# A change to a kernel

A Trainium2 kernel in Tile. Each change is traced through the code before it is run; then its result is given, and at the end why.

## The inputs

From the reference program:

~~~python
D_MODEL = 1024
BATCH = 1
SEQ = 256
DEPTH = 1
ATT_Q_HEADS = 8
ATT_KV_HEADS = 2
ATT_HEAD_DIM = 64
WINDOW = 128
ATT_BLOCK = 128
GLA_HEADS = 4
GLA_DK = 64
GLA_DV = 128
GLA_GATE_RANK = 16
GLA_GATE_NORMALIZER = 16.0
GLA_CHUNK = 64
N_EXPERTS = 32
TOP_K = 4
D_EXPERT = 1024
SWIGLU_LIMIT = 7.0
SWIGLU_ALPHA = 1.702
MOE_BLOCK = 128
NORM_EPS = 1e-6
ATT_WIDTH = ATT_Q_HEADS * ATT_HEAD_DIM
ATT_KV_WIDTH = ATT_KV_HEADS * ATT_HEAD_DIM
GLA_K_WIDTH = GLA_HEADS * GLA_DK
GLA_V_WIDTH = GLA_HEADS * GLA_DV
MIX_WIDTH = ATT_WIDTH + GLA_V_WIDTH
IN_SPLITS = (ATT_WIDTH, ATT_KV_WIDTH, ATT_KV_WIDTH, GLA_K_WIDTH, GLA_K_WIDTH, GLA_V_WIDTH, GLA_V_WIDTH, GLA_GATE_RANK)
IN_WIDTH = 2 * ATT_WIDTH + 2 * ATT_KV_WIDTH + 2 * GLA_K_WIDTH + 2 * GLA_V_WIDTH + GLA_GATE_RANK - ATT_WIDTH
D_FF = 2816
A_HEADS = 8
A_HEAD_DIM = 64
A_WIDTH = A_HEADS * A_HEAD_DIM
MOBA_BLOCK = 256
MOBA_TOPK = 3
Q_CHUNK = 64
G_GROUPS = 8
G_CHUNK = 128
G_WIDTH = 512
G_GROUP_DIM = G_WIDTH // G_GROUPS
def setup_inputs(seed=0):
    out = dict(first_inputs(seed))
    for name, value in second_inputs(seed + 1).items():
        if name != "x":
            out[name + "_2"] = value
    return out
def setup_inputs(seed=0):
    import zlib
    import numpy as np
    out = dict(_drawn_inputs(seed))
    spreads = {}
    factors = {'g_post_mix': 4.626,
     'g_post_ffn': 8.0,
     'g_gla_norm': 2.715,
     'sinks': 4.359,
     'b_router': 3.606,
     'b_mlp1': 7.807,
     'b_mlp2': 8.0,
     'ffn1_norm_2': 2.792,
     'mix_norm_2': 2.812,
     'gmlp_ln_g_2': 8.0,
     'gmlp_ln_b_2': 45.82,
     'gmlp_b_s_2': 3.798,
     'b_gate_2': 8.0,
     'ffn2_norm_2': 3.149}
    for name, (base, spread) in spreads.items():
        noise = np.random.default_rng([zlib.crc32(name.encode()), seed]).standard_normal(out[name].shape)
        drawn = base * np.exp(spread * noise) if base else spread * noise
        out[name] = __import__('jax').numpy.asarray(drawn.astype(out[name].dtype))
    for name, factor in factors.items():
        out[name] = (out[name] * factor).astype(out[name].dtype)
    return out
~~~

## The kernel

This version passes the check below. Parts that the changes do not touch are left out, as marked.

~~~python
from contextlib import ExitStack
import numpy as np
import concourse.bass as bass
import concourse.tile as tile
from concourse import mybir
from concourse.bass import ds
from concourse._compat import with_exitstack
F32 = mybir.dt.float32
F32R = mybir.dt.float32r
BF16 = mybir.dt.bfloat16
I32 = mybir.dt.int32
U32 = mybir.dt.uint32
AF = mybir.ActivationFunctionType
OP = mybir.AluOpType
# ... lines 15 to 40 left out
def body(ctx: ExitStack, tc: tile.TileContext, I, out, dbg=None, n_experts=NE):
# ... lines 42 to 46 left out
    const = ctx.enter_context(tc.tile_pool(name="const", bufs=1))
# ... lines 48 to 61 left out
    FC = S4.enter_context(tc.tile_pool(name="first", bufs=1, side="right"))
# ... lines 63 to 66 left out
    def acc(name):
        return psA.tile([128, 512], F32, name=name, tag="acc")
    def wps(name):
        if len(banks) == 1:
            return banks["w"].tile([128, 512], F32, name=name, tag="w")
        tags = banks["tags"]
        tags.append(tags.pop(0))
        return banks["w"].tile([128, 512], F32, name=name, tag=tags[-1], bufs=1)
# ... lines 75 to 85 left out
    def load_more():
        while state["loaded"] < len(chunks) and slots:
            i = state["loaded"]
            s = slots.pop(0)
            if i >= s[2]:
                continue
# ... lines 92 to 97 left out
            for _ in range(small_at.get(i, 0)):
                if small:
                    nc.sync.dma_start(*small.pop(0))
    def raw(key):
        return tiles[where[key]]
    def done(key):
        slots.append(slot_of[where[key]])
        load_more()
# ... lines 106 to 116 left out
    def add_ada(i, k):
        add(("ada", i, k), (flat(2048), w_ada[k * 128:(k + 1) * 128, i * 2048:(i + 1) * 2048]))
# ... lines 119 to 204 left out
    ones = const.tile([128, 128], F32, name="ones")
# ... lines 206 to 208 left out
    nc.vector.memset(ones, 1.0)
    nc.vector.memset(avg, 1.0 / D)
    pat = [[1, 128]]
    nc.gpsimd.affine_select(ident, ones, pat, OP.is_equal, 0.0, base=0, channel_multiplier=-1)
    nc.gpsimd.affine_select(upper, ones, pat, OP.is_ge, 0.0, base=0, channel_multiplier=-1)
# ... lines 214 to 241 left out
    def iota(name, n, base, mult=0, dtype=F32):
# ... lines 243 to 253 left out
    def split(pool, src, shape, name, tag, bufs, hi_view=None):
        hi = pool.tile(shape, F32R, name=name + "h", tag=tag + "h", bufs=bufs)
        lo = pool.tile(shape, F32R, name=name + "l", tag=tag + "l", bufs=bufs)
        nc.scalar.activation(hi, src, AF.Copy)
        nc.vector.tensor_tensor(lo, src, hi.bitcast(F32), op=OP.subtract)
        return hi, lo
    def mm3(ps, wl, xl, nk, first=True, k0=0):
        (wh, wo), (xh, xo) = wl, xl
        for k in range(nk):
            for a, b in ((wh(k), xh[:, k0 + k, :]), (wh(k), xo[:, k0 + k, :]), (wo(k), xh[:, k0 + k, :])):
                nc.tensor.matmul(ps, a, b, start=first, stop=False, skip_group_check=True)
                first = False
# ... lines 266 to 280 left out
    def rsqrt_of(pool, ss, n, scale):
# ... lines 282 to 284 left out
        nc.scalar.activation(y, ss, AF.Sqrt, scale=scale, bias=eps_t[:, 0:1])
        nc.vector.tensor_scalar(v, ss, scale, EPS, op0=OP.mult, op1=OP.add)
# ... lines 287 to 295 left out
    class Rstd:
# ... lines 297 to 299 left out
        def add(self, c, square):
# ... lines 301 to 303 left out
            nc.tensor.matmul(self.p[32 * g:32 * g + 32, :T], avg, square, start=(c < 4), stop=(c >= 4),
                             tile_position=(0, 32 * g), skip_group_check=True)
# ... lines 306 to 326 left out
        def rows_sb(self):
            rs = self.pool.tile([128, T], F32, name="rs", tag="rs", bufs=1)
            nc.scalar.activation(rs, self.rows(), AF.Copy)
            return rs
    def down3(banks, w, xh, xl, first):
        wh, wl = w
        for c in range(KD):
            o = banks[c // 2][:, (c % 2) * 256:(c % 2) * 256 + 256]
            cs = slice(c * 128, (c + 1) * 128)
            f = first and c % 2 == 0
# ... lines 337 to 342 left out
    class Units:
# ... lines 344 to 349 left out
        def high_to(self, n):
            while self.highs < min(n, len(self.items)):
# ... lines 352 to 356 left out
                else:
                    both = self.pool.tile([128, 2048], F32R, name="u", tag=f"{self.tag}{self.highs % self.bufs}", bufs=1)
                    hi, self.low_of[self.highs] = both[:, 0:1024], both[:, 1024:2048]
                nc.scalar.activation(hi if spec is None else spec(hi), view(raw(key)), AF.Copy)
                self.got[self.highs] = hi
                self.highs += 1
        def emit_to(self, n):
            while self.lows < min(n, len(self.items)):
# ... lines 365 to 372 left out
                nc.vector.tensor_tensor(vl, view(raw(key)), vh.bitcast(F32), op=OP.subtract)
                self.got[self.lows] = (hi, lo)
                self.lows += 1
                if last:
                    done(key)
        def get(self, i):
            self.high_to(i + 1 + self.ahead + self.high)
            self.emit_to(i + 1 + self.ahead)
            return self.got.pop(i)
# ... lines 382 to 404 left out
    class Normed:
# ... lines 406 to 410 left out
        def high(self, c0, c1, x=None):
            for c in range(c0, c1):
                nc.scalar.activation(self.hi[:, c, :], self.x[:, c, :] if x is None else x[:, c - c0, :], AF.Copy,
                                     scale=self.gain(c))
# ... lines 415 to 424 left out
    class Pipe:
        def __init__(self):
            self.steps = []
        def start(self, g):
            if next(g, self) is not self:
                self.steps.append(g)
        def tick(self):
            self.steps = [g for g in self.steps if next(g, self) is not self]
        def drain(self):
            while self.steps:
                self.tick()
    class Attention:
        def __init__(self, pool, bank, qT, kT, v, mask, scale, sink, hi, lo):
            self.pool, self.bank, self.qT, self.kT, self.v, self.mask = pool, bank, qT, kT, v, mask
            self.scale, self.sink, self.hi, self.lo = scale, sink, hi, lo
        def step(self, i):
# ... lines 441 to 458 left out
            if self.sink is None:
                nc.vector.scalar_tensor_tensor(nm, m, -1.0, self.scale[:, :, None].to_broadcast([128, 2, 2]),
# ... lines 461 to 466 left out
            yield
            if self.sink is not None:
                nc.scalar.activation(es, es, AF.Exp)
            for h, b, sl in parts:
                nc.scalar.activation(S[:, h, sl], ps[h][:, sl], AF.Exp, bias=nm[:, b, h:h + 1],
                                     scale=0.125 if self.scale is None else self.scale[:, b:b + 1],
                                     accum_out=l[:, b, h:h + 1])
            yield
            if self.sink is not None:
                nc.vector.tensor_tensor(l, l, es, op=OP.add)
            nc.vector.reciprocal(rl, l)
            yield
            for h, b, sl in parts:
                nc.scalar.activation(S[:, h, sl], S[:, h, sl], AF.Copy, scale=rl[:, b, h:h + 1])
            yield
            PT = pool.tile([128, 2, 3, 128], F32, name="PT", tag="PT", bufs=1)
            for h in range(2):
                pt = wps("ptp")
                for s in range(3):
                    transpose(pt[:, s * 128:(s + 1) * 128], S[:, h, s * 128:(s + 1) * 128])
                nc.scalar.activation(PT[:, h], pt[:, :384].rearrange("p (s q) -> p s q", s=3), AF.Copy)
            yield
            po = self.bank("pvo")
            for b in range(2):
                for s in range(2):
                    o = po[64 * s:64 * s + 64, :]
                    v = self.v(i, s, b)
                    if b == 0:
                        nc.tensor.matmul(o[:, 0:256], v, PT[:, s, 0:2, :], start=True, stop=False, skip_group_check=True)
                    else:
                        nc.tensor.matmul(o[:, 128:256], v, PT[:, s, 2, :], start=False, stop=True,
                                         skip_group_check=True)
            yield
            nc.scalar.activation(self.hi[:, i, :], po[:, :T], AF.Copy)
            nc.vector.tensor_tensor(self.lo[:, i, :], po[:, :T], self.hi[:, i, :].bitcast(F32), op=OP.subtract)
    def gain_row(dst, i):
        for q in range(2):
            p = wps("gp")
            for c in range(4):
                nc.tensor.matmul(p[:, c * 128:(c + 1) * 128], gs[:, i, 4 * q + c:4 * q + c + 1].to_broadcast([128, 128]),
                                 ident, start=(c == 0), stop=(c == 3), skip_group_check=True)
            yield
            nc.scalar.activation(dst[q], p, AF.Copy)
    modT = const.tile([128, 48], F32, name="modT")
    vT = const.tile([128, 128], F32, name="vT")
    gs = const.tile([128, 4, 8], F32, name="gs")
    lbias = const.tile([128, NE], F32, name="lbias")
    xT = xpool.tile([128, KD, T], F32, name="xT", tag="xb")
    def whole(j):
        return lambda t: t.rearrange("p (k n) -> p k n", n=256)[:, :, j * 128:(j + 1) * 128]
    def k128(t):
        return t.rearrange("p (k n) -> p k n", n=128)
    def k264(t):
        return t.rearrange("p (k s n) -> p k s n", s=2, n=64)
    with ExitStack() as ph:
        P = ph.enter_context(tc.tile_pool(name="pre", bufs=1, side="right"))
        pipe = Pipe()
        mixh = P.tile([128, 8, T], F32R, name="mixh")
        mixl = P.tile([128, 8, T], F32R, name="mixl")
        S0 = ph.enter_context(ExitStack())
        h1h = h1.tile([128, KD, T], F32R, name="h1h")
        h1l = h1.tile([128, KD, T], F32R, name="h1l")
        sq = E.tile([128, KD, T], F32, name="sq")
        p = acc("cp")
        nc.tensor.transpose(p[:, 0:32], cvec, ident[0:32, 0:32])
        cT = P.tile([128, 8], F32, name="cT")
        nc.vector.tensor_copy(cT, p[:, 0:8])
        ce = P.tile([128, 8], F32, name="ce")
        nc.scalar.activation(ce, cT, AF.Sigmoid)
        cpad = P.tile([128, KD, 32], F32, name="cpad")
        nc.vector.memset(cpad, 0.0)
        nc.vector.tensor_tensor(cpad[:, :, 0], cT, ce, op=OP.mult)
        ps = [wps("xp") for _ in range(4)]
        for b in range(2):
            for c in range(KD):
                transpose(ps[c // 2][:, (c % 2) * 256 + b * 128:(c % 2) * 256 + b * 128 + 128],
                          x_tok[:, b, c * 128:(c + 1) * 128])
        for q in range(4):
            v = ps[q].rearrange("p (a t) -> p a t", a=2)
# ... lines 546 to 551 stand in the diff
            p = modp[i]
            for k in ks:
                w = raw(("ada", i, k))
                for g in range(4):
                    nc.tensor.matmul(p[32 * g:32 * g + 32, :], cpad[:, k, :], w[:, g * 512:(g + 1) * 512],
                                     start=(k == 0), stop=(k == KD - 1), tile_position=(0, 32 * g))
                done(("ada", i, k))
        def modulated(i):
            ms = P.tile([128, 512], F32, name="ms", tag="ms", bufs=1)
            nc.vector.tensor_copy(ms, modp.pop(i))
            yield
            pt = wps("modt")
            for b in range(4):
                transpose(pt[:, b * 128:(b + 1) * 128], ms[:, b * 128:(b + 1) * 128])
            yield
            r0 = row["b_ada"] + 16 * i
            nc.vector.tensor_tensor(modT[:, 16 * i:16 * i + 16].rearrange("p (g b) -> p b g", g=4),
                                    pt.rearrange("p (b g r) -> p b g r", b=4, g=4)[:, :, :, 0],
                                    vT[:, r0:r0 + 16].rearrange("p (g b) -> p b g", g=4), op=OP.add)
        U = Units(Y, 3, 2)
        def k264(t):
            return t.rearrange("p (k s n) -> p k s n", s=2, n=64)
        for j in range(2):
            for a in range(2):
                U.plan(("q", j), (lambda a: lambda t: t.rearrange("p (k s h n) -> p k s h n", s=2, h=2, n=64)[:, :, :, a, :])(a),
                       a == 1, k264)
        for j in (2, 4, 3, 5, 6, 7, 8):
            for a in range(2):
                U.plan(("in", j), whole(a), a == 1, k128)
        st = Rstd(E, acc)
        modulate(0, range(0, 2))
        for c in range(KD):
            st.add(c, sq[:, c, :])
        st.part_out()
        modulate(0, range(2, 3))
        st.tokens()
        modulate(0, range(3, 4))
        rs = st.rows()
        xn = sq
        for c in range(0, KD, 2):
            nc.vector.tensor_tensor(xn[:, c:c + 2, :], xT[:, c:c + 2, :], rs[:, None, :].to_broadcast([128, 2, T]),
                                    op=OP.mult)
        slots.append((xpool, "xb", state["moe_start"]))
        load_more()
        p = acc("vp")
        transpose(p[:, 0:128], vecs)
        nc.vector.tensor_copy(vT, p[:, 0:128])
        modulate(0, range(4, KD))
        U.high_to(2)
        pipe.start(modulated(0))
        pipe.drain()
        dump("mod0", modT[:, 0:16])
        nc.vector.scalar_tensor_tensor(gs[:, 0, :], modT[:, 8:16], 1.0, vT[:, 0:8], op0=OP.add, op1=OP.mult)
        ts = {}
        for c in range(KD + 1):
            if c < KD:
                t = ts[c] = E.tile([128, T], F32, name="nt", tag="nt", bufs=3)
                if c % 2:
                    nc.scalar.activation(t, xn[:, c, :], AF.Identity, scale=gs[:, 0, c:c + 1], bias=modT[:, c:c + 1])
                else:
                    nc.vector.tensor_scalar(t, xn[:, c, :], gs[:, 0, c:c + 1], modT[:, c:c + 1], op0=OP.mult, op1=OP.add)
                nc.scalar.activation(h1h[:, c, :], t, AF.Copy)
            if c in (1, 6):
                U.emit_to(c // 6 + 1)
            if c:
                nc.vector.tensor_tensor(h1l[:, c - 1, :], ts.pop(c - 1), h1h[:, c - 1, :].bitcast(F32), op=OP.subtract)
        S2.close()
        Z = S0.enter_context(tc.tile_pool(name="att", bufs=1, side="right"))
        qT = P.tile([128, 4, T], F32, name="qT", tag="qT")
        kT = P.tile([128, T], F32, name="kT", tag="kT")
        gqT = P.tile([128, 2, T], F32, name="gqT", tag="gqT")
        gkT = P.tile([128, 2, T], F32, name="gkT", tag="gkT")
        av = P.tile([128, 2, 128], F32, name="av", tag="av")
        gv = P.tile([128, 2, 512], F32, name="gv", tag="gv")
        sgT = P.tile([128, 4, T], F32, name="sgT", tag="sgT")
        sinks = sink_b.rearrange("p (s i) -> p i s", s=2)
        bps = wps
        A = Attention(Z, acc, qT, lambda i: kT, lambda i, s, b: av[:, b, 64 * s:64 * s + 64], mask1_b, None,
                      lambda i: sinks[:, i, :], mixh[:, 0:4, :], mixl[:, 0:4, :])
# ... lines 631 to 636 left out
        def logit_shift():
            p = bps("lb")
            for k in range(KD):
                nc.tensor.matmul(p[:, 0:NE], modT[:, 24 + k:25 + k].to_broadcast([128, 128]), w_rt[:, k, :],
                                 start=(k == 0), stop=(k == KD - 1))
            yield
            nc.vector.tensor_tensor(lbias, p[:, 0:NE], rout_b, op=OP.add)
# ... lines 644 to 675 left out
        def gla_gate():
            pg = bps("gap")
            for k in range(0, KD, 4):
                for j, h in enumerate((h1h, h1l)):
                    for g in range(4):
                        nc.tensor.matmul(pg[32 * g:32 * g + 32, :T], w_ga[:, k + g, :],
                                         h[:, k + g, :].bitcast(F32),
                                         start=(k + j == 0), stop=(k + j == 5), tile_position=(0, 32 * g),
# ... lines 684 to 745 left out
        def gla_keys(j):
# ... lines 747 to 752 left out
            nc.scalar.activation(late["kdt"][:, :, j, :], pk[:, :256].rearrange("p (b c) -> p b c", b=2), AF.Copy)
# ... lines 754 to 760 left out
                                     gv[r, n // 2, j * 256:(j + 1) * 256], start=(j == 0), stop=False,
                                     skip_group_check=True)
                yield
                for s in range(2):
                    d = slice(64 * s, 64 * s + 64)
                    for j in range(2):
                        o = sts[d, n, j, s * 128:(s + 1) * 128]
                        pv = pkv[d, j * 256 + s * 128:j * 256 + (s + 1) * 128]
                        if n == 0:
                            nc.vector.tensor_copy(o, pv)
                        else:
                            nc.vector.scalar_tensor_tensor(o, sts[d, n - 1, j, s * 128:(s + 1) * 128],
                                                           dec[d, 4 * j + n:4 * j + n + 1], pv, op0=OP.mult, op1=OP.add)
        def gla_out():
            o_sb = late["o"] = P.tile([128, 2, 4, 128], F32, name="o_sb", tag="qT")
            for b in range(2):
                po = bps("po")
                for h in range(4):
                    nc.tensor.matmul(po[:, h * 128:(h + 1) * 128], AT[:, h, b, :], gv[:, b, h * 128:(h + 1) * 128],
                                     start=(h == 0), stop=False, skip_group_check=True)
                for j in range(2):
                    for c in range(2):
                        n = 2 * b + c
                        if n == 0:
                            continue
                        nc.tensor.matmul(po[64 * c:64 * c + 64, j * 256:(j + 1) * 256], qe[:, j, n * 64:(n + 1) * 64],
                                         sts[:, n - 1, j, :], start=False, stop=False, skip_group_check=True)
                yield
                nc.scalar.activation(o_sb[:, b], po.rearrange("p (h v) -> p h v", h=4), AF.Copy)
                scr = Z.tile([128, 4, 128], F32, name="scr", tag="gexp", bufs=2)
                nc.scalar.activation(scr, po.rearrange("p (h v) -> p h v", h=4), AF.Square, scale=128.0 ** -0.5)
                nc.vector.tensor_reduce(ss[:, b * 4:b * 4 + 4], scr, axis=AX.X, op=OP.add)
            nc.vector.tensor_scalar(ss, ss, EPS, None, op0=OP.add)
            r = rsqrt(Z, ss, 8, "gr")
            for h in range(4):
                for b in range(2):
                    nc.vector.scalar_tensor_tensor(o_sb[:, b, h, :], o_sb[:, b, h, :], r[:, b * 4 + h:b * 4 + h + 1],
                                                   glan_b, op0=OP.mult, op1=OP.mult)
                if h % 2 == 0:
                    yield
        def gla_end(h):
            pt = bps("ot")
            for b in range(2):
                transpose(pt[:, b * 128:(b + 1) * 128], late["o"][:, b, h, :])
            yield
            of = Z.tile([128, T], F32, name="of", tag=("ks", "kd", "qs", "bT")[h])
            nc.vector.scalar_tensor_tensor(of, pt[:, :T], 0.5, sgT[:, h, :], op0=OP.mult, op1=OP.mult)
            nc.scalar.activation(mixh[:, 4 + h, :], of, AF.Copy)
            yield
            nc.vector.tensor_tensor(mixl[:, 4 + h, :], of, mixh[:, 4 + h, :].bitcast(F32), op=OP.subtract)
        gs1 = []
        def gain_rows():
            nc.vector.tensor_tensor(gs[:, 1, :], modT[:, 16:24], vT[:, 8:16], op=OP.mult)
            yield
            gs1.extend(P.tile([128, 512], F32, name="gs1", tag=t) for t in ("gqT", "gkT"))
            yield from gain_row(gs1, 1)
        def gains():
            nc.vector.scalar_tensor_tensor(gs[:, 2, :], modT[:, 32:40], 1.0, vT[:, 16:24], op0=OP.add, op1=OP.mult)
            nc.vector.tensor_tensor(gs[:, 3, :], modT[:, 40:48], vT[:, 24:32], op=OP.mult)
            nc.vector.tensor_tensor(w_rt, w_rt, gs[:, 2, :][:, :, None].to_broadcast([128, KD, NE]), op=OP.mult)
            yield
        def both(*steps):
            for g in steps:
                yield from g
        start = {
            0: [first_biases],
            1: [gla_gate],
            5: [lambda: A.step(0)],
            7: [lambda: A.step(1)],
            9: [lambda: A.step(2), gla_scale],
            11: [lambda: A.step(3)],
            12: [lambda: gla_keys(0)],
            13: [lambda: gla_keys(1), lambda: gla_scores(0)],
            14: [lambda: gla_scores(1)],
            15: [lambda: gla_scores(2), gla_states],
            16: [lambda: gla_scores(3)],
            17: [gla_out],
        }
        modulations = {3: 1, 5: 2, 7: 2, 9: 2, 11: 2, 13: 2, 15: 2, 17: 3}
        left = [(i, k) for i in (1, 2) for k in range(KD)]
# ... lines 841 to 849 stand in the diff
            mm3(ps[:, :T], pair(w), (h1h, h1l), KD)
            pipe.tick()
            z = ps[:, :T]
            if u < 4:
                nc.scalar.activation(qT[:, u, :], z, AF.Copy)
            elif u == 4:
                nc.scalar.activation(kT, z, AF.Copy)
            elif u == 5 or 10 <= u < 14:
                tmp = Y.tile([128, T], F32, name="vtmp", tag="vtmp", bufs=2)
                nc.scalar.activation(tmp, z, AF.Copy)
                pipe.start(later(to_tok(tmp, av if u == 5 else gv[:, :, (u - 10) * 128:(u - 9) * 128])))
            elif u < 8:
                nc.scalar.activation(gkT[:, u - 6, :], z, AF.Copy)
            elif u < 10:
                nc.scalar.activation(gqT[:, u - 8, :], z, AF.Copy, scale=0.125)
            else:
                i = u - 14
                nc.scalar.activation(sgT[:, i, :], z, AF.Tanh, scale=0.5)
                nc.vector.scalar_tensor_tensor(sgT[:, i, :], sgT[:, i, :], 1.0, z, op0=OP.add, op1=OP.mult)
            for g in start.get(u, ()):
                pipe.start(g())
            modulate_some(modulations.get(u, 0))
        S1.close()
        more_slots(rst, "ringb", NB, state["moe_end"])
        Y = rst.enter_context(tc.tile_pool(name="ringc", bufs=1))
        U = Units(Y, NC, 1, tag="ringc")
        for j in range(4):
            rows2(U, ("out", j))
        pipe.tick()
        parts = ((0, 0), (1, 0), (0, 1), (1, 1))
        y_ps = [acc("y") for _ in parts]
        def out_k(k, w, n):
            b, h = parts[n]
            t, cs = slice(b * 128, (b + 1) * 128), slice(h * 512, (h + 1) * 512)
            for i, (x, v) in enumerate(((mixh, w[0]), (mixl, w[0]), (mixh, w[1]))):
                nc.tensor.matmul(y_ps[n], x[:, k, t], v[:, cs], start=(k + i == 0), stop=(k + i == 9),
                                 skip_group_check=True)
        for k in range(6):
            if k == 4:
                pipe.drain()
                S0.close()
                more_slots(rst, "ringd", ND, state["moe_end"])
                dump("mixT", mixh.bitcast(F32))
                load_table(AF.Sqrt)
            w = U.get(k)
            for n in range(4):
                out_k(k, w, n)
            pipe.tick()
# ... lines 898 to 903 stand in the diff
            b, h = parts[n]
            sq = P.tile([128, 512], F32, name="sq1", tag="ms", bufs=1)
            nc.scalar.activation(sq, x, AF.Square, accum_out=ssum[:, i, h, b:b + 1])
        def gained(n):
            nc.vector.tensor_tensor(ys[n], y_ps[n], gs1[parts[n][1]], op=OP.mult)
        for n, (b, h) in enumerate(parts):
            for k in (6, 7):
                out_k(k, w[k - 6], n)
            squares(0, y_ps[n], n)
            if n == 3:
                r = token_rstd(P, 0)
            else:
                gained(n)
        slots.extend((Y, f"ringc{i}", state["moe_end"]) for i in range(NC))
        load_more()
        for n, (b, h) in enumerate(parts):
            xv = x_tok[:, b, h * 512:(h + 1) * 512]
            if n == 2:
                gained(3)
            nc.vector.scalar_tensor_tensor(xv, ys[n], r[:, b:b + 1], xv, op0=OP.mult, op1=OP.add)
            squares(1, xv, n)
    S4.close()
    def vcol(name):
        return lambda c: vT[:, row[name] + c:row[name] + c + 1]
    order = {}
    seq1, seq2 = [], []
    def plan_block():
        def reg(name):
            order[name] = len(U.items)
        def plan_ffn(n, seq):
            for f in range(NF):
                seq.append(("gu", f))
                if f == 2:
                    seq.append(("d", 0))
                if f > 1 and (n == 1 or f < NF - 2):
                    seq.append(("d", f - 1))
            seq.extend(("d", f) for f in range(NF - 1 if n == 1 else NF - 3, NF))
            for kind, f in seq:
                p, a = divmod(f, 2)
                if kind == "gu":
                    for s in ("g", "u"):
                        reg((s, n, f))
                        U.plan((s, n, p), whole(a), a == 1, k128)
                else:
                    reg(("d", n, f))
                    U.plan(("d", n, p), (lambda a: lambda t: t[:, a * 1024:(a + 1) * 1024])(a), a == 1)
        plan_ffn(1, seq1)
        for s, js in (("in2", IN2), ("gate", range(8))):
            for j in js:
                for a in range(2):
                    reg((s, j, a))
                    U.plan((s, j), whole(a), a == 1, k128)
        for j in range(2):
            for a in range(2):
                for s in ("ba", "bg"):
                    reg((s, j, a))
                    U.plan((s, j), (lambda a: lambda t: t.rearrange("p (k n) -> p k n", n=512)[:, :, a * 256:(a + 1) * 256])(a),
                           a == 1, lambda t: t.rearrange("p (k n) -> p k n", n=256))
        for j in range(4):
            for a in range(2):
                reg(("out2", j, a))
                U.plan(("out2", j), whole(a), a == 1, k128)
        plan_ffn(2, seq2)
    def swiglu(F, n, xn, seq, down, each=None, y=None):
        sp = {}
        gups = {}
        st = Stats(B, acc) if y is None else Rstd(B, acc, y)
        known = 1 if y is None else 2
        rs = None
        def act(f, halves=((0, 2),)):
            gu = F.tile([128, 2, T], F32, name="gu", tag="gu", bufs=2)
            s = F.tile([128, T], F32, name="fs", tag="fs", bufs=2)
            for a0, a1 in halves:
                p = gups[f][a0][:, a0 * T:a1 * T].rearrange("p (a t) -> p a t", t=T)
                nc.vector.tensor_tensor(gu[:, a0:a1, :], p,
                                        rs[:, None, :].to_broadcast([128, a1 - a0, T]), op=OP.mult)
                if a0 == 0:
                    nc.scalar.activation(s, gu[:, 0, :], AF.Sigmoid)
                    nc.vector.tensor_tensor(s, gu[:, 0, :], s, op=OP.mult)
                if a1 == 1:
                    yield
# ... lines 985 to 987 left out
        for kind, f in seq:
            if kind == "gu":
                last = f == NF - 1
                gups[f] = [acc("gu") if y is not None and f < 2 else wps("gu")] * 2
                if last:
                    gups[f] = gups[f][0], wps("gu")
                mm3(gups[f][0][:, 0:T], pair(U.get(order[("g", n, f)])), xn.pair, KD)
# ... lines 995 to 1005 left out
                mm3(gups[f][1][:, T:2 * T], pair(U.get(order[("u", n, f)])), xn.pair, KD, first=last)
# ... lines 1007 to 1014 left out
    def ffn1(x, xn, x_out, gain, y):
        dps = []
        def down(f, sp):
            if not dps:
                dps.extend(acc("dn") for _ in range(4))
            down3(dps, U.get(order[("d", 1, f)]), *sp, f == 0)
# ... lines 1021 to 1032 left out
    with ExitStack() as ph:
# ... lines 1034 to 1046 left out
        def gather_rows(sel, w, between=None):
            ps = []
            for q in range(2):
                p = wps("xrp")
                if q == 0:
# ... lines 1052 to 1059 left out
                    first = p
                else:
                    for n, pn in ((0, p), (1, first)):
# ... lines 1063 to 1067 left out
                    ps += [p, first]
            return ps
        def gather_out(ps, w):
            xr = []
            for q in range(2):
                xr.append(P.tile([128, 512], F32, name="xr", tag="yl" if q else "yh", bufs=1))
                nc.scalar.activation(xr[q][0:w, :], ps[1 + q][0:w, :], AF.Copy, scale=ps[0][0:w, :])
            return ps[1:], xr
        def gather_half(ps, q, w, xgs):
# ... lines 1077 to 1079 left out
            for i, xg in enumerate(xgs):
                for c in range(4):
                    k = 4 * q + c
                    at = p[:, c * w + i * CAP:c * w + (i + 1) * CAP]
                    if c < 2:
                        nc.scalar.activation(xg[:, k, :], at, AF.Identity, scale=gs[:, 2, k:k + 1],
                                             bias=modT[:, 24 + k:25 + k])
                    elif c == 2:
# ... lines 1088 to 1093 left out
        def gather_few(sel, w, xg):
# ... lines 1095 to 1099 left out
            p = wps("xrp")
            for b in range(2):
                for x in (x_hi, x_lo):
                    for g in range(n):
                        nc.tensor.matmul(p[w * g:w * g + w, 0:m], ys[:, b], x[:, b, g * m:(g + 1) * m].bitcast(F32),
                                         start=(b == 0 and x is x_hi), stop=(b == 1 and x is x_lo),
                                         skip_group_check=True, tile_position=(0, w * g))
            xr = P.tile([128, 512], F32, name="xr", tag="yh", bufs=1)
            nc.scalar.activation(xr[:, 0:m], p[:, 0:m], AF.Copy)
            m //= 128
            qs = [p, wps("xrt")]
# ... lines 1111 to 1113 left out
            for c in range(m):
# ... lines 1115 to 1120 left out
                else:
                    for g in range(n):
                        k = m * g + c
                        nc.scalar.activation(xg[:, k, :], at[:, g], AF.Identity, scale=gs[:, 2, k:k + 1],
# ... lines 1125 to 1135 left out
        nc.gpsimd.affine_select(strict, ones, pat, OP.is_gt, 0.0, base=0, channel_multiplier=-1)
# ... lines 1137 to 1139 left out
        pts = [acc("ht") for _ in range(4)]
# ... lines 1141 to 1144 left out
        pl = wps("pl")
        for h in range(2):
# ... lines 1147 to 1150 left out
            nc.scalar.activation(x1[:, 4 * h:4 * h + 2, :], pts[2 * h].rearrange("p (a t) -> p a t", a=2), AF.Copy)
# ... lines 1152 to 1154 left out
        for c in range(KD):
            g = c % 4
            nc.tensor.matmul(pl[32 * g:32 * g + 32, :T], w_rt[:, c, :], x1[:, c, :], start=(c < 4), stop=(c >= 4),
                             tile_position=(0, 32 * g), skip_group_check=True)
        lpart = P.tile([128, T], F32, name="lpart", tag="og")
        nc.scalar.activation(lpart, pl[:, :T], AF.Copy)
        pl = wps("pl2")
# ... lines 1162 to 1165 left out
        o_ps = [acc("moe_o") for _ in range(4)]
        for p in o_ps:
            nc.tensor.matmul(p, oh3[96:128, 0:1].to_broadcast([32, 128]), b13[96:128, 0:512], start=True, stop=False,
                             skip_group_check=True, tile_position=(96, 0))
# ... lines 1170 to 1172 left out
        def up_start(us, w, e):
            for u, i, c in blocks(us, w):
                nc.tensor.matmul(u, oh3[:, e:e + 1].to_broadcast([128, w]), b13[:, i * 512:(i + 1) * 512], start=True,
                                 stop=False, skip_group_check=True, tile_position=(0, c))
# ... lines 1177 to 1182 left out
        for h in range(2):
            for b in range(2):
                cs = slice(h * 512, (h + 1) * 512)
                nc.scalar.activation(x_hi[:, b, cs], x_tok[:, b, cs], AF.Copy)
# ... lines 1187 to 1203 left out
        for b in range(2):
            with nc.allow_low_precision(reason="zeros and ones"):
                nc.vector.tensor_reduce(M[:, b, :], oh[:, b].rearrange("p k e -> p e k"), axis=AX.X, op=OP.add)
        pp = wps("pp")
# ... lines 1208 to 1250 left out
        def slots_of(e, sel, w, pm):
            for b in range(2):
                for c in range(128 // w):
                    nc.tensor.matmul(pm[w * c:w * c + w, 0:2], sel[:, b, :].bitcast(F32), gt2[:, b, e, :],
                                     start=(b == 0), stop=(b == 1), skip_group_check=True, tile_position=(0, w * c))
# ... lines 1256 to 1258 left out
        def glu(us, a_sb, rs=(0,)):
            for r in rs:
# ... lines 1261 to 1266 left out
                nc.scalar.activation(s, g, AF.Sigmoid, scale=1.702)
# ... lines 1268 to 1270 left out
        def turn(a_sb, rs, aT, pt):
            for r in rs:
                for h in range(2):
                    transpose(pt[:, (2 * r + h) * 128:(2 * r + h + 1) * 128], a_sb[:, r, h * 128:(h + 1) * 128])
                nc.scalar.activation(aT[:, r * 256:(r + 1) * 256], pt[:, r * 256:(r + 1) * 256], AF.Copy)
        def down_q(yp, w, wt, q, aT, part=None):
# ... lines 1277 to 1279 left out
            for h in range(2):
                a = aT[:, (2 * r + h) * 128 + c * w:(2 * r + h) * 128 + (c + 1) * w]
                for d in range(n):
                    o = h * D + d * m
                    if part is not None:
                        if o // 512 != part:
                            continue
                        o %= 512
                    nc.tensor.matmul(yp[w * d:w * d + w, 0:m], a, wt[:, o:o + m],
                                     start=(q + h == 0), stop=(q + h == 4), skip_group_check=True,
                                     tile_position=(0, w * d))
        def rows_out(yp, w, tg):
# ... lines 1292 to 1294 left out
            nc.scalar.activation(yh, yp[:, 0:m], AF.Copy, scale=tg[:, 1:2])
# ... lines 1296 to 1300 left out
        def spread(rows, w, sg, by_bank=False):
            n = 128 // w
            for g in range(n // 2):
# ... lines 1304 to 1308 left out
                for y, b, dh in steps:
                    p = slice(w * dh, w * dh + w)
                    nc.tensor.matmul(o_part(b, dh, n), sg[p, b * 128:(b + 1) * 128], y[p, :], start=False,
                                     stop=False, skip_group_check=True, tile_position=(w * dh, 0))
# ... lines 1313 to 1317 left out
        def next_slots(e, q, done):
            nc.vector.tensor_scalar(q[:, :, e:e + 1], q[:, :, e:e + 1], -float(done), None, op0=OP.add)
            sel = select(lambda b: q[:, b, e:e + 1][:, :, None], 1, MORE, "selx", 1)[:, :, 0]
            pm = wps("pm")
# ... lines 1322 to 1324 left out
        def further(e, ax):
# ... lines 1326 to 1335 left out
            us = [wps("v")]
            up_start(us, MORE, e)
            for k in range(KD):
                for u, i, c in blocks(us, MORE):
                    nc.tensor.matmul(u, xgx[:, k, :], load(("m1", e, k), i), start=False, stop=(k == KD - 1),
                                     skip_group_check=True, tile_position=(0, c))
            glu(us, ax)
            aTx = P.tile([128, 256], F32, name="aTx", tag="s", bufs=1)
            turn(ax, (0,), aTx, wps("apt"))
            yp = wps("yp")
# ... lines 1346 to 1359 left out
        for e in range(n_experts):
# ... lines 1361 to 1366 left out
            def up(i, ks, us=us, xg=xg, e=e, j=j):
                for k in ks:
                    for u, n, c in blocks(us, CAP)[2 * i:2 * i + 2]:
                        nc.tensor.matmul(u, xg[j][:, k, :], raw(("m1", e, k))[:, n * 512:(n + 1) * 512],
                                         start=False, stop=(k == KD - 1), skip_group_check=True, tile_position=(0, c))
# ... lines 1372 to 1378 left out
            def up_more(ks, e=e):
                vs = [wps("v")]
                if 0 in ks:
                    up_start(vs, MORE, e)
                for k in ks:
                    for u, n, c in blocks(vs, MORE):
                        nc.tensor.matmul(u, xgx[:, k, :], raw(("m1", e, k))[:, n * 512:(n + 1) * 512], start=(k == 4),
                                         stop=(k % 4 == 3), skip_group_check=True, tile_position=(0, c))
                return vs[0]
            vx = P.tile([128, 512], F32, name="vx", tag="aT", bufs=1)
            with tc.If(more > 0):
                next_slots(e, q1, CAP)
                nc.scalar.activation(vx, up_more(range(4)), AF.Copy)
            done(("m1", e, 0))
            for k in range(1, 4):
                up(0, (k,))
                up(1, (k,))
                done(("m1", e, k))
# ... lines 1397 to 1409 left out
            if e == n_experts - 1:
                for k in range(4, KD):
                    up(0, (k,))
                    up(1, (k,))
                    done(("m1", e, k))
# ... lines 1415 to 1418 left out
            else:
# ... lines 1420 to 1425 left out
                for k in range(4, KD):
                    up(1, (k,))
                    done(("m1", e, k))
            if e == min(BIAS_AT, n_experts - 1):
# ... lines 1430 to 1432 left out
                pt = wps("gtp")
                for b in range(2):
                    transpose(pt[:, b * 128:(b + 1) * 128], gd[:, b].rearrange("p g e -> p (g e)"))
                nc.scalar.activation(gT, pt[:, :T], AF.Copy)
                dump("gT", gT[0:32, :])
                for g in range(2):
                    if g:
                        between()
                    for b in range(2):
                        for q in (g, g + 2):
                            r = slice(32 * q, 32 * q + 32)
                            nc.tensor.matmul(o_part(b, q, 4), gT[r, b * 128:(b + 1) * 128], b2[r, :], start=False,
                                             stop=False, skip_group_check=True, tile_position=(32 * q, 0))
# ... lines 1446 to 1450 left out
            pt = wps("apt")
# ... lines 1452 to 1457 left out
            with tc.If(more > 0):
                aTx = P.tile([128, 256], F32, name="aTx", tag="s", bufs=1)
                turn(ax, (0,), aTx, wps("apt"))
                yx = wps("yp")
                for q in range(4):
                    down_q(yx, MORE, raw(("m2", e, q)), q, aTx)
            banks["tags"] = tags
            yp = wps("yp")
            for q in range(4):
                down_q(yp, CAP, raw(("m2", e, q)), q, aT)
                done(("m2", e, q))
# ... lines 1469 to 1491 left out
        pts = [wps("x2t").rearrange("p (a t) -> p a t", a=2) for _ in range(4)]
# ... lines 1493 to 1521 left out
        for q in range(4):
# ... lines 1523 to 1525 left out
            else:
                nc.scalar.activation(x, pts[q], AF.Copy)
# ... lines 1528 to 1543 left out
    pipe = Pipe()
    with ExitStack() as mx:
# ... lines 1546 to 1570 left out
        def turned(src, dst, scale=None):
            for a in range(2):
                pt = acc("tt2")
# ... lines 1574 to 1577 left out
                if scale is None:
                    nc.scalar.activation(d, pt[:, :256].rearrange("p (b c) -> p b c", b=2), AF.Copy)
                else:
                    for b in range(2):
                        nc.scalar.activation(d[:, b, :], pt[:, b * 128:(b + 1) * 128], AF.Copy, scale=scale[:, b:b + 1])
        def gelu2(ps, rs, dst, j):
# ... lines 1584 to 1589 left out
            nc.scalar.activation(t, t, AF.Tanh, scale=0.7978845608028654 * 0.044715)
# ... lines 1591 to 1596 left out
        def values2(ps, dst):
            d = W3.tile([128, 2, T], F32, name="vt2", tag="vt2", bufs=1)
            nc.scalar.activation(d, ps, AF.Copy)
            yield
            yield from turned(d, dst, st.r.y)
        def spatial_weights(ws, wT):
            for q in range(2):
                pt = acc("wst")
                for g in range(4):
                    transpose(pt[:, g * 128:(g + 1) * 128], ws[:, q * 4 + g, :])
                nc.scalar.activation(wT[:, q * 4:q * 4 + 4, :], pt.rearrange("p (g i) -> p g i", g=4), AF.Copy)
# ... lines 1608 to 1626 left out
        def spatial(i):
            pm = acc("mx")
# ... lines 1629 to 1640 left out
            nc.scalar.activation(gmh[:, i, :], t, AF.Copy)
            yield
            nc.vector.tensor_tensor(gml[:, i, :], t, gmh[:, i, :].bitcast(F32), op=OP.subtract)
        st = Stats(B, acc)
        rs = None
        held = []
        for n, j in enumerate(IN2):
            ps = wps("z2")
            for a in range(2):
                mm3(ps[:, a * T:(a + 1) * T], pair(U.get(order[("in2", j, a)])), xn.pair, KD, first=(a == 0))
                pipe.tick()
# ... lines 1652 to 1655 left out
                elif 2 * n + a == 1:
# ... lines 1657 to 1659 left out
                elif 2 * n + a == 2:
# ... lines 1661 to 1665 left out
            while rs is not None and held:
                k, z = held.pop(0)
                i = 2 * (k % 2)
                if k < 2:
                    nc.scalar.activation(q2[:, i:i + 2, :], z, AF.Copy)
                elif k < 4:
                    nc.vector.tensor_tensor(k2[:, i:i + 2, :], z, rs[:, None, :].to_broadcast([128, 2, T]), op=OP.mult)
                elif k < 6:
                    pipe.start(values2(z, v2[:, :, i * 128:(i + 2) * 128]))
                else:
                    pipe.start(gelu2(z, rs, None if k < 8 else vg[:, :, i * 128:(i + 2) * 128], i))
            if n == 4:
                pipe.start(spatial_weights(ws, wT))
            if n == NORM_AT:
                pipe.start(layer_norm())
        A = Attention(W3, acc, q2, lambda i: k2[:, i, :], lambda i, s, b: v2[:, b, 128 * i + 64 * s:128 * i + 64 * s + 64],
                      mask2_b, y8, None, ath, atl)
        for j in range(8):
            ps = wps("gt")
            for a in range(2):
                mm3(ps[:, a * T:(a + 1) * T], pair(U.get(order[("gate", j, a)])), xn.pair, KD, first=(a == 0))
                pipe.tick()
                c = 2 * j + a
                if c < 4:
                    pipe.start(spatial(c))
                if c in (2, 5, 8, 11):
                    pipe.start(A.step(c // 3))
# ... lines 1693 to 1695 left out
            for a in range(2):
                nc.scalar.activation(g[:, a, :], g[:, a, :], AF.Tanh, scale=0.5, bias=hb[:, 2 * j + a:2 * j + a + 1])
        pipe.drain()
# ... lines 1699 to 1705 left out
        def merged(c, ps):
# ... lines 1707 to 1710 left out
            nc.scalar.activation(mgh[:, c, :], g[:, 0, :], AF.Copy)
            yield
            nc.vector.tensor_tensor(mgl[:, c, :], g[:, 0, :], mgh[:, c, :].bitcast(F32), op=OP.subtract)
        for j in range(2):
            for a in range(2):
                ua, ug = (U.get(order[(s, j, a)]) for s in ("ba", "bg"))
                for o in range(2):
                    ps = wps("br")
                    mm3(ps[:, 0:T], pair(ua, 256, o * 128), (ath, atl), 4)
                    mm3(ps[:, T:2 * T], pair(ug, 256, o * 128), (gmh, gml), 4, first=False)
                    pipe.tick()
                    pipe.start(merged(j * 4 + a * 2 + o, ps))
        pipe.drain()
        x4 = xpool.tile([128, KD, T], F32, name="x4", tag="xb")
        xn = Normed(B, x4, vcol("ffn2_norm_2"))
        for j in range(4):
            for a in range(2):
                c = 2 * j + a
                ps = wps("o2")
                mm3(ps[:, :T], pair(U.get(order[("out2", j, a)])), (mgh, mgl), KD)
# ... lines 1731 to 1742 left out
    def turn_x4(f):
# ... lines 1744 to 1748 left out
        elif f < 5:
            b, h, cs = part(f - 1)
            pt = wps("x4t")
            for c in range(4):
                transpose(pt[:, c * 128:(c + 1) * 128], x4[:, 4 * h + c, b * 128:(b + 1) * 128])
            nc.scalar.activation(x5[:, b, cs], pt, AF.Copy)
        elif f == NF - 1:
# ... lines 1756 to 1762 left out
    def down2(f, sp):
        if f == 0:
            dps.extend(acc("dn") for _ in parts)
        w = U.get(order[("d", 2, f)])
# ... lines 1767 to 1774 left out
    def sums(n):
# ... lines 1776 to 1783 left out
    def mean_square(b):
        s5, v, y, a = (F.tile([128, 1], F32, name=f"s5{i}", tag=f"s5{i}", bufs=2) for i in range(4))
        nc.vector.tensor_tensor(s5, ssum[:, 0, 0, b:b + 1], ssum[:, 0, 1, b:b + 1], op=OP.add)
        nc.scalar.activation(y, s5, AF.Sqrt, scale=1.0 / D, bias=eps_t[:, 0:1])
# ... lines 1788 to 1798 left out
    def scaled(n, r, queue):
# ... lines 1800 to 1803 left out
        elif n == 1:
            nc.vector.tensor_scalar(o, o, r, None, op0=OP.mult)
        else:
            nc.scalar.activation(o, o, AF.Copy, scale=r)
        queue.dma_start(out[0, b * 128:(b + 1) * 128, cs], o)
    for n, i in ((0, 0), (1, 0), (0, 1), (1, 1), (2, 0), (2, 1), (3, 0), (3, 1)):
        down_part(n, *held[i])
        if i:
            sums(n)
            if n == 2:
                first = mean_square(0)
            if n < 3:
                gained(n)
    r = factor(*first)
# ... lines 1818 to 1844 left out
~~~

## The check

Each version is built for the chip and then run in the instruction-level simulator with its race detector on. The run must end, and the outputs must be finite and agree with the reference within bounds. A version can fail by a data race, a semaphore race, a deadlock, NaN or inf, wrong values, a read of memory that it has not written, or a refusal by the build. The simulator fills memory that was never written with NaN and refuses most reads of bytes that still belong to an earlier tile. Tile gives a tile its slot at its first write; tiles of one tag take their slots in the order in which the code first writes them, while other ready work may be reordered; a deadlock over slots is found when the kernel is built.

## Change 1, to the kernel above

~~~diff
--- before.py
+++ after.py
@@ -546,6 +546,21 @@
             nc.vector.tensor_copy(xT[:, 2 * q:2 * q + 2, :], v)
             nc.scalar.activation(sq[:, 2 * q:2 * q + 2, :], v, AF.Square)
         modp = {}
+        sums = {}
+        def modulate_rows(i, k):
+            t = raw(("ada", i, k))
+            if k == 0:
+                sums[i] = t
+                nc.gpsimd.tensor_scalar(t, t, cpad[:, 0, 0:1], None, op0=OP.mult)
+            else:
+                nc.gpsimd.scalar_tensor_tensor(sums[i], t, cpad[:, k, 0:1], sums[i], op0=OP.mult, op1=OP.add)
+                done(("ada", i, k))
+        def modulate_sums(i):
+            modp[i] = acc("modp")
+            for g in range(4):
+                nc.tensor.matmul(modp[i][32 * g:32 * g + 32, :], ones[:, 0:32], sums[i][:, g * 512:(g + 1) * 512],
+                                 start=True, stop=True, tile_position=(0, 32 * g))
+            done(("ada", i, 0))
         def modulate(i, ks):
             if 0 in ks:
                 modp[i] = acc("modp")
@@ -841,9 +856,12 @@
         def modulate_some(n):
             for _ in range(n):
                 i, k = left.pop(0)
+                if i == 2:
+                    modulate_rows(i, k)
+                    continue
                 modulate(i, (k,))
                 if k == KD - 1:
-                    pipe.start(both(modulated(1), logit_shift(), gain_rows()) if i == 1 else both(modulated(2), gains()))
+                    pipe.start(both(modulated(1), logit_shift(), gain_rows()))
         for u in range(18):
             ps = wps("proj")
             w = U.get(u)
@@ -898,6 +916,9 @@
             if k == 2:
                 for h in range(4):
                     pipe.start(gla_end(h))
+            if k == 4:
+                modulate_sums(2)
+                pipe.start(both(modulated(2), gains()))
         w = U.get(6), U.get(7)
         ys = [t[:, i, :] for t in (P.tile([128, 2, 512], F32, name="ys", tag=n) for n in ("gv", "qT")) for i in range(2)]
         def squares(i, x, n):
~~~

### Trace

**Step 1. Hunks, in order.**
- Hunk 1 adds `sums`, `modulate_rows` and `modulate_sums`. The first runs on GpSimd over the ring tiles `("ada", i, k)` with `cpad[:, k, 0:1]` as scalar. The second takes a tile by `acc("modp")` (tag "acc" in `psA`), runs four matmuls, then `done(("ada", i, 0))`.
- Hunk 2 makes `modulate_some` send every i = 2 chunk to `modulate_rows`, and no longer starts `both(modulated(2), gains())` there.
- Hunk 3 adds `modulate_sums(2)` and the start of `both(modulated(2), gains())` after `pipe.tick()` at k = 4 of the six-trip output loop. It touches PSUM tag "acc", tag "ms" of `P`, a `wps` bank, `modT[:, 32:48]`, `gs[:, 2]` and `gs[:, 3]`.

**Step 2. Which chunks go where.** `left` has 16 entries and `modulations` totals 1+2+2+2+2+2+2+3 = 16. By u = 9, seven are taken: (1,0) to (1,6). u = 11 takes (1,7) and (2,0); u = 13 takes (2,1), (2,2); u = 15 takes (2,3), (2,4); u = 17 takes (2,5) to (2,7). So `sums[2]` is set at u = 11, before every accumulate, and all eight rows are traced before the output loop.

**Step 3. Is the arithmetic the same?** The old path forms the sum over k and partitions of `cpad[p,k,0]*w[p,n]`. The new one forms the sum over k per partition, then a matmul with `ones[:, 0:32]` sums the partitions. Each of 32 output rows in group g carries it; the old path had it in column 0 of 32. `modulated` reads only `[:, :, :, 0]` after the transpose, that is, row 32g. The value is the same up to rounding.

**Step 4. Operands of the new instructions.** The GpSimd operands are `t` and `cpad`, both SBUF, so the ban on GpSimd touching PSUM is not met. `cpad[:, k, 0:1]` is [128, 1] and was written by the memset and the multiply. The matmuls have K = 128, M = 32 and N = 512, one 2 KiB bank; quadrant g agrees with `tile_position=(0, 32 * g)`. Per the Trainium skill's page on PSUM, the flag-clear covers only the written quadrants of the bank, so four `start=True` do not clear each other. `ones` is written by the memset near the top.

**Step 5. The held ring slot.** `modulate_rows(2, 0)` does not call `done`, so one ring slot stays out from u = 11 to k = 4, then `modulate_sums` returns it. Chunks loaded meanwhile use the other slots. The ring size and whether its pool outlives `S1.close()` stand in left-out lines, so nothing is concluded here.

**Step 6. How many "acc" slots are there?** `ps = [wps("xp") for _ in range(4)]` keeps four one-bank tiles live: the loop with b = 1 writes each again after all four have been written, and they are read after that. So the `w` pool holds at least four banks. PSUM has eight banks per partition, leaving at most four to `psA`. `y_ps = [acc("y") for _ in parts]` needs four live at once: `out_k(k, w, n)` for k = 0 writes n = 0 to 3 and all go on accumulating through k = 7. So `psA` gives tag "acc" exactly four slots.

**Step 7. What holds them at k = 4?** At k = 0 the four `y_ps` tiles take first writes. At k = 4 the loop drains, runs the four `out_k`, ticks, and then `modulate_sums(2)` asks for a fifth "acc" tile. Its first write is the g = 0 matmul. It must wait until some `y_ps` tile is released, which needs all accessors of that tile done, among them `out_k(5)`, `out_k(6)`, `out_k(7)`, `squares(0, y_ps[n], n)` and `gained(n)`.

Does that alone stop the build? Not if the scheduler may take the later `out_k` matmuls ahead of the stalled one, since they do not depend on it by data; whether a left-out line fixes the order of TensorE's instructions is not seen. The question is whether every release of a `y_ps` tile depends on `modp[2]`.

**Step 8. The tag "ms".** `pipe.start(both(modulated(2), gains()))` runs the generator at once to its first yield, which traces `ms = P.tile([128, 512], F32, name="ms", tag="ms", bufs=1)` and `nc.vector.tensor_copy(ms, modp.pop(i))`. Later `squares` traces `sq = P.tile([128, 512], F32, name="sq1", tag="ms", bufs=1)`: same pool, same tag, one slot. Tiles of one tag are first written in code order, so this `ms` precedes all four `sq1` tiles of `squares(0, ...)`.

The links:
- `modp[2]` waits for an "acc" slot, hence for the release of a `y_ps[n]`.
- Release of any `y_ps[n]`, n = 0 to 3, needs `squares(0, y_ps[n], n)`, which reads it with `AF.Square`.
- That activation writes `sq1`, which waits for tag "ms" to be given to `ms` and released.
- `ms` is first written by the copy from `modp[2]`, which waits for the matmuls into `modp[2]`.

The circle closes, and all four parts call `squares`, so no schedule escapes. In the earlier code the modulation bank was taken and copied around u = 17, before `y_ps` was written.

**Step 9. Hunk 3's remaining generator steps.** The loop is `for k in range(6)`. After the start at k = 4, one tick remains, at k = 5: it emits the transposes of `ms`. The `modT[:, 32:48]` add and `gains()` need further ticks, and the printed lines up to `S4.close()` hold no tick or drain. `gs[:, 2, :]` and `modT[:, 24 + k]` feed the expert input; `modT[:, 32:40]` feeds `gs[:, 2]`. Whether a left-out line drains `pipe` before them is not seen. If none does, `gs[:, 2]` is read unwritten, but only in a run.

**Step 10. Weighing.** The slot cycle of step 8 rests on printed lines and the eight-bank limit, holds on every schedule, and is met when the kernel is built. The missing ticks of step 9 would show only in simulation, after that. The forecast is a deadlock over the "acc" and "ms" slots found at build.

Verdict before the run: it deadlocks (chance of passing: 3 in 100).

### Result

The version was refused by the build.

~~~text
ValueError: I-1177: Engine Pool is invalid for TensorScalarPtr instruction. Must be DVE. A scalar_tensor_tensor runs only on the Vector engine (DVE), and the compiler refuses the program. Use nc.vector.scalar_tensor_tensor
  line 1863, in kernel: body(tc, args, out)
  line 889, in body: modulate_some(modulations.get(u, 0))
  line 860, in modulate_some: modulate_rows(i, k)
  line 556, in modulate_rows: nc.gpsimd.scalar_tensor_tensor(sums[i], t, cpad[:, k, 0:1], sums[i], op0=OP.mult, op1=OP.add)
~~~

## Trying a fix

The message refuses the Pool engine for the `scalar_tensor_tensor` in `modulate_rows`. The call `modulate_some` reaches it first for chunk (2,1) at u = 13; the `tensor_scalar` for (2,0) was accepted at u = 11. Step 4 checked only memory, not the engine. A repair can split the accumulate into a GpSimd multiply and a GpSimd add, which keeps the work off TensorE and VectorE. Behind it stands the circle of step 8: `modulate_sums(2)` at k = 4 needs an "acc" slot from `y_ps`, whose squares wait for the earlier `ms`. Taking the sums at u = 17, right after chunk (2,7), puts both tiles before `y_ps` and restores the ticks missed in step 9, so the start in hunk 3 goes.

~~~diff
--- before.py
+++ after.py
@@ -554,5 +554,6 @@
                 nc.gpsimd.tensor_scalar(t, t, cpad[:, 0, 0:1], None, op0=OP.mult)
             else:
-                nc.gpsimd.scalar_tensor_tensor(sums[i], t, cpad[:, k, 0:1], sums[i], op0=OP.mult, op1=OP.add)
+                nc.gpsimd.tensor_scalar(t, t, cpad[:, k, 0:1], None, op0=OP.mult)
+                nc.gpsimd.tensor_tensor(sums[i], sums[i], t, op=OP.add)
                 done(("ada", i, k))
         def modulate_sums(i):
@@ -859,4 +860,7 @@
                 if i == 2:
                     modulate_rows(i, k)
+                    if k == KD - 1:
+                        modulate_sums(i)
+                        pipe.start(both(modulated(i), gains()))
                     continue
                 modulate(i, (k,))
@@ -917,7 +921,4 @@
                 for h in range(4):
                     pipe.start(gla_end(h))
-            if k == 4:
-                modulate_sums(2)
-                pipe.start(both(modulated(2), gains()))
         w = U.get(6), U.get(7)
         ys = [t[:, i, :] for t in (P.tile([128, 2, 512], F32, name="ys", tag=n) for n in ("gv", "qT")) for i in range(2)]
~~~

The multiply has the form already accepted for chunk (2,0), and the add is a plain two-input GpSimd operation on SBUF. The bank and `ms` return to the place where the unchanged kernel copied them, so the slot circle opens and `gains()` gets its ticks. The remaining risk is the ring slot held from u = 11 to u = 17: with one slot fewer, a later `raw` could ask for a chunk not yet loaded. The ring size is unseen, but a pass is likely. Chance of passing: 77 in 100.

The patched version passed the check.

The run confirms that the split accumulate builds and the values hold; the patched version was not run on a chip. The patch cures the refusal. Hunk 3's place at k = 4 is given up: the sums' matmuls are now traced at u = 17. No run tested that move alone, so the slot circle is not proven. `nc.vector.scalar_tensor_tensor` would mend the refused line too, but puts the accumulate on VectorE.

## Why change 1 failed

The deciding rule comes from the message: a `scalar_tensor_tensor` belongs to the Vector engine, whatever memory its operands lie in. Before the change nothing broke it: that version passed the check, every printed call of the instruction is on `nc.vector`, and the modulation sums were formed by matmuls. The add that the patch leaves on GpSimd is an ordinary elementwise operation there, as the Trainium skill's GPSIMD Engine Reference describes.

On a chip. The build refuses this version, so no program exists and nothing reaches a chip.

The trace in hindsight. Step 4 left out the deciding check. It tested "`t` and `cpad`, both SBUF" and the [128, 1] shape, which hold, but did not ask whether Pool has a `scalar_tensor_tensor` at all. Every printed use outside the change was `nc.vector.scalar_tensor_tensor(`, which was reason to check the engine.

Step 10 forecast the wrong fault: it weighed the slot cycle against the missing ticks, and a refusal of the instruction was not among its candidates. The refusal is raised inside the call, while Tile schedules on leaving its context, so a slot cycle could be reported only later.

Steps 6 to 8, the cycle over "acc" and "ms", and the missing ticks of step 9 were never put to the test: the build ended first, and the patched version takes both tiles before `y_ps` and starts the generator at u = 17. Steps 2 and 3 recount correctly. The last sentence of step 8 is off in one point: in the earlier code the bank of `modp[2]` was taken at u = 11, with chunk (2,0), and only copied at u = 17; both still precede the first writes of `y_ps`.

To carry over. When a change issues an instruction on an engine that did not run it before, check that the instruction itself is allowed on that engine, separately from its operands' memory and shape. Rank a refusal raised at the call ahead of a slot cycle, which Tile can find only when it schedules.
